# A change to a kernel

A Trainium2 kernel in Tile. Each change is traced through the code before it is run; then its result is given, and at the end why.

## The inputs

From the reference program:

~~~python
D_MODEL = 1024
BATCH = 1
SEQ = 128
DEPTH = 1
DEC_BATCH = 1
DEC_SEQ = 512
PAST_LEN = 256
GRID_W = 64
D_MIX = D_MODEL
D_RWKV = D_MIX // 2
HEAD_A = 64
N_HEADS_A = D_RWKV // HEAD_A
D_FNET = D_MIX // 4
N_FNET_GROUPS = 4
FNET_GW = D_FNET // N_FNET_GROUPS
D_POOL = D_MIX - D_RWKV - D_FNET
POOL_WINDOWS = (2, 4, 8, 16)
POOL_GW = D_POOL // len(POOL_WINDOWS)
DECAY_LORA = 64
AAA_LORA = 64
GATE_LORA = 128
N_DIR = 2
D_FF = 4 * D_MODEL
RMS_EPS = 1e-6
GN_EPS = 64e-5
R_OFF = 0
K_OFF = R_OFF + D_RWKV
V_OFF = K_OFF + D_RWKV
WD_OFF = V_OFF + D_RWKV
AD_OFF = WD_OFF + N_DIR * DECAY_LORA
GD_OFF = AD_OFF + N_DIR * AAA_LORA
SHIFT_END = GD_OFF + GATE_LORA
F_OFF = SHIFT_END
P_OFF = F_OFF + D_FNET
D_IN = P_OFF + D_POOL
kernel_name = "hybrid_rwkv7_fnet_pool_prefix_dit_step"
F32 = jnp.float32
_drawn_inputs = setup_inputs
def setup_inputs(seed: int = 0) -> dict:
    key = jax.random.key(seed)
    ks = jax.random.split(key, 32)
    nrm = lambda k, shape, s: jax.random.normal(k, shape, F32) * s
    D = D_MODEL
    return {
        "x_prompt": nrm(ks[0], (BATCH, SEQ, D), 1.0),
        "x_sample": nrm(ks[1], (DEC_BATCH, DEC_SEQ, D), 1.0),
        "state_wkv": nrm(ks[2], (DEC_BATCH, DEPTH, N_DIR, N_HEADS_A, HEAD_A, HEAD_A), 0.5),
        "c": nrm(ks[3], (DEC_BATCH, D), 1.0),
        "c_ctx": nrm(ks[4], (D,), 1.0),
        "w_ada": nrm(ks[5], (DEPTH, D, 6 * D), 0.5 * D ** -0.5),
        "b_ada": nrm(ks[6], (DEPTH, 6 * D), 0.02),
        "norm1_g": 1.0 + nrm(ks[7], (DEPTH, D), 0.05),
        "w_in": nrm(ks[8], (DEPTH, D, D_IN), D ** -0.5),
        "mu_shift": jax.random.uniform(ks[9], (DEPTH, SHIFT_END), F32),
        "w0": jax.random.uniform(ks[10], (DEPTH, N_DIR, D_RWKV), F32, -6.0, -1.0),
        "w_up": nrm(ks[11], (DEPTH, N_DIR, DECAY_LORA, D_RWKV), 0.1 * DECAY_LORA ** -0.5),
        "a0": nrm(ks[12], (DEPTH, N_DIR, D_RWKV), 0.1),
        "a_up": nrm(ks[13], (DEPTH, N_DIR, AAA_LORA, D_RWKV), 0.1 * AAA_LORA ** -0.5),
        "g_up": nrm(ks[14], (DEPTH, GATE_LORA, D_RWKV), GATE_LORA ** -0.5),
        "k_k": 0.85 + nrm(ks[15], (DEPTH, D_RWKV), 0.05),
        "k_a": 1.0 + nrm(ks[16], (DEPTH, D_RWKV), 0.05),
        "r_k": nrm(ks[17], (DEPTH, N_HEADS_A, HEAD_A), 0.1),
        "ln_x_w": 1.0 + nrm(ks[18], (DEPTH, D_RWKV), 0.05),
        "ln_x_b": nrm(ks[19], (DEPTH, D_RWKV), 0.02),
        "w_fnet": nrm(ks[20], (DEPTH, N_FNET_GROUPS, FNET_GW, FNET_GW), FNET_GW ** -0.5),
        "w_pool": nrm(ks[21], (DEPTH, len(POOL_WINDOWS), POOL_GW, POOL_GW), POOL_GW ** -0.5),
        "pool_scale": 1.0 + nrm(ks[22], (DEPTH, D_POOL), 0.05),
        "w_out": nrm(ks[23], (DEPTH, D_MIX, D), D_MIX ** -0.5),
        "norm2_g": 1.0 + nrm(ks[24], (DEPTH, D), 0.05),
        "w_ff1": nrm(ks[25], (DEPTH, D, D_FF), D ** -0.5),
        "w_ff2": nrm(ks[26], (DEPTH, D_FF, D), D_FF ** -0.5),
        "final_norm_g": 1.0 + nrm(ks[27], (D,), 0.05),
    }
def setup_inputs(seed=0):
    import zlib
    import numpy as np
    out = dict(_drawn_inputs(seed))
    spreads = {}
    factors = {'state_wkv': 6.341,
     'w_up': 6.604,
     'ln_x_w': 8.0,
     'ln_x_b': 48.388,
     'pool_scale': 8.0,
     'norm2_g': 4.065}
    for name, (base, spread) in spreads.items():
        noise = np.random.default_rng([zlib.crc32(name.encode()), seed]).standard_normal(out[name].shape)
        drawn = base * np.exp(spread * noise) if base else spread * noise
        out[name] = __import__('jax').numpy.asarray(drawn.astype(out[name].dtype))
    for name, factor in factors.items():
        out[name] = (out[name] * factor).astype(out[name].dtype)
    return out
~~~

## The kernel

This version passes the check below. Parts that the changes do not touch are left out, as marked.

~~~python
import itertools
import math
from contextlib import ExitStack
from types import SimpleNamespace
import numpy as np
import concourse.bass as bass
import concourse.bacc as bacc
import concourse.tile as tile
from concourse import mybir
from concourse.bass_utils import run_bass_kernel_spmd
F32 = mybir.dt.float32
F32R = mybir.dt.float32r
# ... lines 13 to 16 left out
P = 128
D = 1024
KB = 8
NP_ = 128
NS = 512
NT = NP_ + NS
# ... lines 23 to 25 left out
NJ = 4
# ... lines 27 to 51 left out
AH = 2
SLT = 1000000000
# ... lines 54 to 56 left out
EWO = 0
EPL = 1
# ... lines 59 to 70 left out
URG = 0.4
RB = 2
# ... lines 73 to 75 left out
MR = 0.15
# ... lines 77 to 81 left out
GE = 200.0
SCHED = ("BL", "BP", "MR", "GAP", "DGAP", "EPS", "DN", "LA", "UG", "URG", "BE", "GE", "SLT", "NB", "BN", "PB")
STAGES = [{"BL": 500.0, "LA": 2, "BP": 6000.0, "GE": 100.0}, {"BE": 200.0, "MR": 0, "GE": 200.0}, {"BP": 4000.0, "NB": 4, "EPS": 50.0}, {"UG": 4}]
LATS = dict(PP=0.0, PV=197.0, PS=197.0, PG=197.0, VP=110.0, VV=125.0, VS=130.0, VG=155.0, SP=100.0, SV=130.0, SS=60.0, SG=130.0,
            GP=80.0, GV=70.0, GS=70.0, GG=110.0)
SL = 0.5
WB = 3
NPAD = 1
FPO = 3
TA = 4
SR = 0.5
PR = 0.7
LA = 1
LT = 4
PW = 4
# ... lines 97 to 103 stand in the diff
ENGS = (mybir.EngineType.PE, mybir.EngineType.DVE, mybir.EngineType.Activation, mybir.EngineType.Pool)
LEVELS = (1, 2, 4, 8, 16, 32)
GROUPS = (((0, 1), (2, 3, 4, 5), (6, 7, 8, 9)), ((0, 1), (6, 7, 8, 9), (2, 3, 4, 5)))
PV = {}
_n = 0
for _name, _k in (("b_ada", 48), ("norm1_g", 8), ("mu_shift", 15), ("w0", 8), ("a0", 8), ("k_k", 4), ("k_a", 4),
                  ("r_k", 4), ("ln_x_w", 4), ("ln_x_b", 4), ("pool_scale", 2), ("norm2_g", 8)):
    PV[_name] = _n
    _n += _k
NPV = _n
def constants():
    f = np.float32
    c = {}
# ... lines 117 to 121 left out
    for i, m in enumerate(LEVELS):
        same = (s // (2 * m)) == (t // (2 * m))
# ... lines 124 to 132 left out
    def dft(n, scale):
        a = 2 * np.pi * ((np.arange(n)[:, None] * np.arange(n)[None, :]) % n) / n
        return np.cos(a) * scale, np.sin(a) * scale
# ... lines 136 to 153 left out
class Clock:
# ... lines 155 to 159 left out
    def __init__(self):
        self.free = dict.fromkeys("PVSGD", 0.0)
        self.done, self.used, self.slots = {}, {}, {}
        self.end = 0.0
    def cost(self, e, name, out, a, k):
# ... lines 165 to 174 left out
        if k.get("op") == ALU.pow:
# ... lines 176 to 178 left out
        if e == "V" and name in ("tensor_scalar", "scalar_tensor_tensor") and a[0].space != PSUM and len(a) < 4:
            return 68.0 + 0.52 * n
        if e == "G" and name != "tensor_tensor":
            return 160.0 + 0.83 * n
        return self.FIXED[e] + self.RATE[e] * n
    def tile(self, x):
        t = x.tensor
        n = t.name
        if n not in self.done:
            self.done[n] = self.used[n] = 0.0, "P"
            m = getattr(t, "tag_meta", None)
            if m is not None:
                q = self.slots.setdefault(t.cap_key, [])
                q.append(n)
                b = t.bufs or m.bufs
                if len(q) > b:
                    self.done[n] = self.used[q[-1 - b]]
        return n
    def note(self, e, name, out, a, k):
        rd = [self.tile(x) for x in list(a) + list(k.values()) if hasattr(x, "tensor")]
        outs = [self.tile(x) for x in (out, k.get("accum_out")) if x is not None]
        at = self.free["S" if e == "A" else e]
        for n in rd + outs:
            t, src = self.done[n]
            at = max(at, t + LATS.get(src + e, 100.0))
# ... lines 204 to 212 left out
        for n in outs:
            self.done[n] = t, e
        for n in rd + outs:
            self.used[n] = max(self.used[n], (t, e))
        if e not in "AD":
            self.end = max(self.end, t)
        return at, t
class Timed:
    def __init__(self, clock, key, eng):
        self.clock, self.key, self.eng = clock, key, eng
    def __getattr__(self, name):
        fn = getattr(self.eng, name)
        key = dict(S="A").get(self.key, "D") if name == "dma_start" else self.key
# ... lines 226 to 229 left out
class Task:
    def __init__(self, gen, clock, ready=0.0, **kw):
        self.gen, self.clock, self.ready, self.state = gen, clock, ready, None
        self.__dict__.update(kw)
    def step(self):
        c = self.clock
        c.end = self.ready
        self.state = next(self.gen, "end")
        self.ready = c.end + RD
        if isinstance(self.state, (int, float)):
            self.ready += self.state
        elif hasattr(self.state, "tensor"):
            self.ready = c.done[self.state.tensor.name][0] + RD
        return self.state != "end"
def build(nc, tc, T):
    es = ExitStack()
    DRAM = bass.MemoryType.DRAM
    clock = Clock()
    V = Timed(clock, "V", nc.vector)
    S = Timed(clock, "S", nc.scalar)
    G = Timed(clock, "G", nc.gpsimd)
    PE = Timed(clock, "P", nc.tensor)
    dma = Timed(clock, "D", nc.sync).dma_start
    mm = PE.matmul
    def pin(start):
        prev = {}
        for i in nc.cur_bb.bb.instructions[start:]:
            if i.engine in ENGS:
                if i.engine in prev:
                    tc.add_manual_dep(i, prev[i.engine], mybir.DependencyInfo(mybir.DependencyClass.NoSync, mybir.DependencyReason.DATA),
                                      reason="program order")
                prev[i.engine] = i.name
    cp = es.enter_context(tc.tile_pool(name="cp", bufs=1))
    wp = es.enter_context(tc.tile_pool(name="wp", bufs=WB))
    dp = es.enter_context(tc.tile_pool(name="dp", bufs=1, space=DRAM))
    psb = es.enter_context(tc.tile_pool(name="psb", bufs=8, space=PSUM))
    def pm():
        return psb.tile([P, 512], F32, tag="b", name="pb")
    ident = cp.tile([P, P], F32, name="ident")
    dma(ident[:], T["ident"])
    ccr = wp.tile([P, 4, P], F32, tag="raw", name="ccr", bufs=RB)[0:16, 0, :]
    dma(ccr, T["cc"])
    prr = wp.tile([P, 4, P], F32, tag="raw", name="prr", bufs=RB)[0:NPV, 0, :]
    dma(prr, T["params"])
    w_in = T["w_in"].rearrange("(kb p) n -> p kb n", p=P)
    w_out = T["w_out"].rearrange("(kb p) n -> p kb n", p=P)
    w_ff1 = T["w_ff1"].rearrange("(kb p) n -> p kb n", p=P)
    w_ff2 = T["w_ff2"].rearrange("(q kb p) n -> q p kb n", kb=KB, p=P)
    split_copy = [None]
    def order_after(i, before):
        tc.add_manual_dep(i, before.name, mybir.DependencyInfo(mybir.DependencyClass.NoSync, mybir.DependencyReason.DATA), reason="program order")
    def wsplit(src, c0, hf, lo_eng, raw=None, to=None):
        r = raw
        if r is None:
            r = wp.tile([P, 4, P], F32, tag="raw", name="raw", bufs=RB)
            dma(r[:], src[:, 4 * hf:4 * hf + 4, c0:c0 + P])
        hi, lo = to or [wp.tile([P, 4, P], F32R, tag=n, name=n) for n in ("whi", "wlo")]
        split_copy[0] = S.copy(hi[:], r[:]).ins
        lo_eng.tensor_tensor(lo[:], r[:], hi[:].bitcast(F32), op=ALU.subtract)
        return hi, lo
    def gemm_steps(pss, w, a, kb, first, last, extra=0):
        hi, lo = w
        ah, al = a
        k4 = kb % 4
        cols = (slice(0, HB), slice(HB, NT + extra))
        for h, cs in enumerate(cols):
            n = cs.stop - cs.start
            mm(pss[h][:, :n], hi[:, k4, :], ah[:, kb, cs], start=first, stop=False)
            yield
            mm(pss[h][:, :n], hi[:, k4, :], al[:, kb, cs], start=False, stop=False)
            yield
        for h, cs in enumerate(cols):
            mm(pss[h][:, :cs.stop - cs.start], lo[:, k4, :], ah[:, kb, cs], start=False, stop=last)
            if h == 0:
                yield
    def gemm_kb(*args):
        for _ in gemm_steps(*args):
            pass
    def gemm(src, c0, a, lo_eng, halves=(0, 1), extra=0):
        pss = [pm(), pm()]
        for n, hf in enumerate(halves):
            w = wsplit(src, c0, hf, lo_eng)
            for i in range(4):
                gemm_kb(pss, w, a, 4 * hf + i, n == 0 and i == 0, n == len(halves) - 1 and i == 3, extra)
        return pss
# ... lines 315 to 323 left out
    S.activation(sgm[:], cc[:], AF.Tanh, scale=0.5)
    V.tensor_scalar(sgm[:], sgm[:], 0.5, 0.5, op0=ALU.mult, op1=ALU.add)
    sil = cp.tile([P, KB, 32], F32, name="sil")
# ... lines 327 to 335 left out
    def ada_steps(ks, slots, nk, ahead, queue=None):
        todo = [(k, h, k2) for k in ks for h in range(2) for k2 in range(KB // nk)]
        place = {}
        def load(n):
            if queue is None and n < len(todo):
                k, h, k2 = todo[n]
                pool, tag, bufs = slots[n % len(slots)]
                place[n] = pool.tile([P, nk, 512], F32, tag=tag, name="wa", bufs=bufs)
                c0 = k * D + 512 * h
                dma(place[n][:], T["w_ada"][nk * k2 * P:nk * (k2 + 1) * P, c0:c0 + 512].rearrange("(a p) n -> p a n", p=P))
        for n in range(ahead):
            load(n)
        for n, (k, h, k2) in enumerate(todo):
            load(n + ahead)
            r = place.pop(n) if queue is None else queue.pop(0)
            yield r[:]
            if k2 == 0:
                ps = pm()
            for i in range(nk):
                kb = nk * k2 + i
                q = 32 * (kb % 4)
                mm(ps[q:q + 32, :], sil[:, kb, :], r[:, i, :], start=(kb < 4), stop=(kb >= 4), tile_position=(0, q))
            if k2 < KB // nk - 1:
                continue
            asb = wp.tile([P, 512], F32, tag="raw", name="asb", bufs=RB)
            V.tensor_copy(asb[:], ps[:])
            yield asb[:]
            ps2 = pm()
            for i in range(4):
                PE.transpose(ps2[:, i * P:(i + 1) * P], asb[:, i * P:(i + 1) * P], ident[:])
            ms = mod[:, 8 * k + 4 * h:8 * k + 4 * h + 4, :]
            V.tensor_reduce(ms, ps2[:].rearrange("p (n q c) -> p n c q", n=4, q=4)[:, :, 0:2, :], axis=mybir.AxisListType.X, op=ALU.add)
            V.tensor_tensor(ms, ms, pv("b_ada", 8 * k + 4 * h, 4).unsqueeze(2).broadcast_to([P, 4, 2]), op=ALU.add)
            yield
    def ada_load(pool, k, h, k2, tag):
        r = pool.tile([P, 2, 512], F32, tag=tag, name="wa")
        dma(r[:], T["w_ada"][2 * k2 * P:2 * (k2 + 1) * P, k * D + 512 * h:k * D + 512 * h + 512].rearrange("(a p) n -> p a n", p=P))
# ... lines 373 to 376 left out
    gs2 = cp.tile([P, 8, 2], F32, name="gs2")
# ... lines 378 to 380 left out
    SEG = ((0, slice(0, NP_)), (1, slice(NP_, NT)))
    HALF = [slice(h * HB, (h + 1) * HB) for h in range(2)]
    PCS = (slice(0, 512), slice(512, NT))
    mcs = ExitStack()
    mc = mcs.enter_context(tc.tile_pool(name="mc", bufs=1))
# ... lines 386 to 400 left out
    ap_ = acs.enter_context(tc.tile_pool(name="ap", bufs=1, side="right"))
    hh = ap_.tile([P, KB, NT + 2], F32R, name="hhi")
    hl = ap_.tile([P, KB, NT + 2], F32R, name="hlo")
    act1 = (hh, hl)
    pads = [ap_.tile([P, NT + 4], F32, name=f"pad{i}") for i in range(NPAD)]
    xin = [T["x_prompt"]] + [T["x_sample"][i * P:(i + 1) * P] for i in range(4)]
# ... lines 407 to 424 left out
    ycd = [dp.tile([P, NT], F32, name=f"ycd{i}") for i in range(8)]
    ukd = [[dp.tile([P, NT], F32, name=f"ukd{j}{i}") for i in range(3)] for j in range(NJ)]
    npad = [0]
    def evac(pss, pp, o=0, b=None):
        for (to, ps, cs, i) in ((0, 0, slice(0, NP_), 0), (NP_, 0, slice(NP_, HB), 1), (HB, 1, slice(0, HB), 1)):
# ... lines 430 to 432 left out
        if id(pss) not in biases:
# ... lines 434 to 447 left out
    def proj(pool, pss, mi, out, b=None):
        pp = padded(pool)
        evac(pss, pp, b=b)
# ... lines 451 to 464 left out
        at = clock.done[ps.tensor.name][0] + 197.0
# ... lines 466 to 472 left out
        for cs in PCS:
# ... lines 474 to 478 left out
    def fnet(fp):
# ... lines 480 to 499 left out
        def load(t):
            dss.append(fp.tile([P, 2 * H1], F32, tag="ds", name="ds", bufs=2))
            S.dma_start(dss[-1][:], T["dft_s"][t * P:(t + 1) * P, :])
# ... lines 503 to 537 left out
    def pool_mix(fp):
# ... lines 539 to 550 left out
        for pb in range(2):
# ... lines 552 to 556 left out
            def doubling(shape, n, src, sl, tag):
# ... lines 558 to 565 left out
                lo, hi = 0, n + 2 * hw
                prev, w = cur, 1
                while w < wmax:
                    prev, cur = cur, new()
                    l, r = (1, 0) if w == 1 else (w // 2, w // 2)
                    lo, hi = lo + l, hi - r
# ... lines 572 to 610 left out
        for cs in PCS:
# ... lines 612 to 617 left out
    def first():
        with tc.tile_pool(name="pq", bufs=1) as pq:
# ... lines 620 to 622 left out
            xt, wa, ws = [], [], {}
            atags = [f"wa{i % 4}" for i in range(8)] + ["x1", "x2", "x3", "x4", "wa0", "wa1", "wa2", "wa3"]
            def wload(b, hf):
                ws[b, hf] = wp.tile([P, 4, P], F32, tag="raw", name="raw", bufs=RB) if b >= NRAW else pq.tile([P, 4, P], F32, name=f"w{b}{hf}") if b < 3 else w3[:, hf]
                dma(ws[b, hf][:], w_in[:, 4 * hf:4 * hf + 4, early[b][0]:early[b][0] + P])
            def load(n=4):
                for _ in range(n):
                    wa.append(ada_load(pq, *todo.pop(0), atags.pop(0)))
# ... lines 631 to 653 left out
            ada = ada_steps((1, 0), None, 2, 0, wa)
# ... lines 655 to 657 left out
            ada = itertools.chain(ada, itertools.repeat("end"))
# ... lines 659 to 674 left out
            def scale(t, st):
# ... lines 676 to 709 left out
                asb = wp.tile([P, 512], F32, tag="raw", name="asb", bufs=RB)
# ... lines 711 to 738 left out
            order = [(0, 0), (1, 0), (2, 0), (0, 1), (1, 1), (2, 1), (3, 0), (3, 1), (4, 0), (4, 1)]
# ... lines 740 to 812 left out
    def begin(j, c=None):
# ... lines 814 to 826 left out
        sq = tmp("sq")
# ... lines 828 to 831 left out
        for cs, ps in rr:
# ... lines 833 to 864 left out
    ctx, slots, tokens = {}, [], []
    aux, preps, side, slow, slow2, gemms = queues = [[] for _ in range(6)]
    then = []
    late = {}
    def task(gen, ready=None, **kw):
        return Task(gen, clock, clock.end if ready is None else ready, **kw)
# ... lines 871 to 878 left out
    def in_rest():
# ... lines 880 to 882 left out
        loads = [(b[2], hf) for b in blocks for hf in range(2)]
        def load():
            if loads:
                c0, hf = loads.pop(0)
                return wsplit(w_in, c0, hf, G if EWI else V)
        w = load()
        for j, i, off, mi in blocks:
            pss = [pm(), pm()]
            for hf in range(2):
                for k4 in range(4):
                    if k4 == 1:
                        w2 = load()
# ... lines 895 to 898 left out
                w = w2
                if hf == 0:
                    yield w[1]
            while aux:
# ... lines 903 to 909 left out
            else:
# ... lines 911 to 913 left out
                def finish(j=j, i=i, mi=mi, pp=pp, u=u):
# ... lines 915 to 918 left out
                    if j == -1:
                        S.activation(sg[:], sg[:], AF.Tanh, scale=0.5)
                        V.tensor_scalar(sg[:], sg[:], 0.5, 0.5, op0=ALU.mult, op1=ALU.add)
                        late["sg"] = True
# ... lines 923 to 925 left out
                    if i == 2:
                        ready.add(j)
            aux.append(task(finish()))
            yield
    ready = {0}
    def prep(c, d, g, pool, out):
# ... lines 932 to 939 left out
        cs = slice(c0 * C, c0 * C + w)
        def gtmp(tag, bufs=1):
# ... lines 942 to 948 left out
        t0 = gtmp("t0")
        S.activation(t0, ps[:, 0:w], AF.Tanh, scale=0.5, bias=hw0[:, 4 * d + j:4 * d + j + 1])
# ... lines 951 to 954 left out
        S.activation(ta, ps[:, 0:w], AF.Tanh, scale=0.5, bias=hw0[:, 8 + 4 * d + j:8 + 4 * d + j + 1])
        if EPT:
            G.tensor_scalar(t0, t0, -0.5 * DECAY, -0.5 * DECAY, op0=ALU.mult, op1=ALU.add)
        else:
            V.tensor_scalar(t0, t0, -0.5 * DECAY, -0.5 * DECAY, op0=ALU.mult, op1=ALU.add)
        L = gtmp("t1")
        if d == 0:
            V.tensor_tensor_scan(L, rmask[:, 0:w], t0, 0.0, op0=ALU.mult, op1=ALU.add)
        else:
            V.tensor_tensor_scan(L[:, ::-1], rmask[:, 0:w], t0[:, ::-1], 0.0, op0=ALU.mult, op1=ALU.add)
# ... lines 965 to 968 left out
        if EKD:
            S.activation(kd, ta, AF.Identity, scale=hka[:, j:j + 1], bias=oka[:, j:j + 1])
# ... lines 971 to 974 left out
        IP = gtmp("t0")
        S.activation(IP, L, AF.Exp, scale=-1.0)
# ... lines 977 to 1001 left out
    def group(c, d, g, pool, own, pc, AR, BK):
# ... lines 1003 to 1009 left out
        cs = slice(c0 * C, c0 * C + w)
# ... lines 1011 to 1065 left out
        for li in range(1, len(LEVELS)):
# ... lines 1067 to 1076 left out
            if not last:
# ... lines 1078 to 1080 left out
                for i, R in enumerate(HR):
# ... lines 1082 to 1142 left out
        for ii, l in enumerate(range(n) if d == 0 else range(n - 1, -1, -1)):
            x = c[d]["x"]
            if not (g == 2 and ii == n - 1):
# ... lines 1146 to 1150 left out
                S.activation(xn[HR[1], 1, :], ps[HR[1], 0:C], AF.Copy, scale=pc[HR[1], l:l + 1])
# ... lines 1152 to 1155 left out
        if g == 0:
# ... lines 1157 to 1161 left out
            S.copy(so[:], ps[:, 0:C])
            dma(T["out_state"][d, P * j:P * j + P, :], so[:])
        y = c["y"]
        if c0 not in c["ydone"]:
            c["ydone"].add(c0)
            S.copy(y[:, cs], psy[:, 0:w])
        else:
            V.tensor_tensor(y[:, cs], psy[:, 0:w], y[:, cs], op=ALU.add)
    def post(c):
        j, y = c["j"], c["y"]
        pss = mm2(bones[:], y)
        yield
        for cs, ps in pss:
            V.scalar_tensor_tensor(y[:, cs], ps, -1.0 / C, y[:, cs], op0=ALU.mult, op1=ALU.add)
        yield
        sq = tmp("sq")
        S.activation(sq, y[:], AF.Square)
# ... lines 1179 to 1181 left out
        pss = yield from rsq_bcast(sq, ALU.mult, 1.0 / C, ALU.add, 64e-5)
        for cs, ps in pss:
            V.scalar_tensor_tensor(y[:, cs], y[:, cs], pv("ln_x_w", j), ps, op0=ALU.mult, op1=ALU.mult)
        bo = tmp("sq")
        pss = mm2(bones[:], kds)
        yield
        for cs, ps in pss:
            V.tensor_tensor(bo[:, cs], ps, c["v"][:, cs], op=ALU.mult)
        V.scalar_tensor_tensor(y[:], y[:], pv("ln_x_b", j), bo, op0=ALU.add, op1=ALU.add)
        while "sg" not in late:
            yield
        pss = mm2(gup[:, P * j:P * j + P], sg)
        yield
# ... lines 1195 to 1201 stand in the diff
        todo, left, active, prepared, begun = list(todo), {}, [], [], {0}
        chained = [0.0, 0.0]
        for j, g, d in todo:
            left[j] = left.get(j, 0) + 1
        spent = [0.0]
        used = [0.0, 0.0]
        late_g = False
        turn = 0
        t0 = max(clock.free.values())
        clock.free = dict.fromkeys(clock.free, t0)
        def one_prep(j, g, d):
            tok = tokens.pop(0)
            out = []
            yield from prep(ctx[j], d, g, tok, out)
            prepared.append((j, g, d, tok, out[0], clock.end))
        def gemm_step():
            t = clock.free["P"]
            n = next((n for n, x in enumerate(gemms) if hasattr(x.state, "tensor") and x.state.tensor.name.startswith("asb")), None)
            if n is None:
                n = next((n for n, x in enumerate(gemms) if x.ready <= t + 200.0), 0)
            if not gemms[n].step():
                gemms.pop(n)
            spent[0] += clock.free["P"] - t
        while todo or active or prepared or preps:
            q_ = stages[min(3, (total - len(todo)) // 6)]
            now = clock.free["P"]
            while todo and not preps and tokens and len(prepared) < q_.LA and todo[0][0] in ctx:
                j = todo[0][0]
                preps.append(task(one_prep(*todo.pop(0)), ctx[j]["at"]))
            for j in range(1, NJ):
                if j not in begun and j in ready and (j == 1 or j - 2 in done):
                    begun.add(j)
                    side.append(task(begin(j), now))
            while prepared and slots and len(active) < NW and "vt" in ctx[prepared[0][0]]:
                j, g, d, tok, ops, at = prepared.pop(0)
                sl = slots.pop(0)
                if fills:
                    fills.pop(0)()
                active.append(task(group(ctx[j], d, g, *sl, *ops), at, slot=sl, j=j, d=d, tok=tok))
            if then and all(t.state == "end" for t in tail) and not aux:
                then.pop(0)()
            urgent = [q for q in (side, aux) if q and not any(x[0] in ctx for x in todo) and todo]
            for n in range(q_.NB):
                now = clock.free["P"]
                busy = max(clock.free["V"], clock.free["S"])
                if preps and preps[0].ready <= now + q_.BE and busy <= now + (q_.BP if not prepared else q_.BL):
                    step(preps)
                    if not q_.PB:
                        break
                    continue
                if busy > now + (q_.BP if urgent else q_.BL if not n else q_.BN):
                    break
                turn += 1
                for q in (aux, side, slow, slow2) if turn % 2 else (aux, side, slow2, slow):
                    if q and q[0].ready <= now + q_.BE:
                        step(q)
                        break
                else:
                    break
            now = clock.free["P"]
            able = [a for n, a in enumerate(active) if not (a.state == "chain" and any(b.d == a.d for b in active[:n]))]
            for a in able:
                if a.state == "chain":
                    a.ready = max(a.ready, chained[a.d])
            ahead = sum(1 for x in todo if x[0] in ctx) + len(preps) + len(prepared)
            nxt = [x[0] for x in todo if x[0] not in ctx]
# ... lines 1268 to 1274 stand in the diff
                used[1] += clock.free["P"] - t
                continue
            if not able:
                live = [q for q in queues if q]
                if live:
                    q = min(live, key=lambda q: max(q[0].ready, now))
                    step(q)
                continue
            a = min(able, key=lambda a: max(a.ready, now + q_.EPS))
            gap = a.ready - now
            if gap > q_.GAP and gemms and min(x.ready for x in gemms) <= now + q_.GE:
                gemm_step()
                continue
            if gap > q_.DGAP:
                mm(pm()[:, 0:q_.DN], lm2[:, 0:P], lm2[:, 0:q_.DN], start=True, stop=True)
                if gap > 2 * q_.DGAP:
                    continue
            inner = a.state
            t = clock.free["P"]
            a.step()
            used[1] += clock.free["P"] - t
            if a.state == "chain":
                tokens.append(a.tok)
                slots.append(a.slot)
            if inner == "chain" or getattr(a, "inchain", False):
                a.inchain = True
                chained[a.d] = a.ready
            if a.state == "end":
                active.remove(a)
                left[a.j] -= 1
                if left[a.j] == 0:
                    def close(j=a.j):
                        yield from post(ctx[j])
                        done.add(j)
                    side.append(task(close()))
        while any(queues):
# ... lines 1311 to 1313 left out
    done = set()
    gemms.append(task(in_rest()))
    tail[0] = gemms[0]
    first()
    def open_slots(pool, n, tag, ptok, ntok):
        slots.extend((pool, x) for x in make_sets(pool, n, tag))
        tokens.extend([ptok] * ntok)
    pA = mcs.enter_context(tc.tile_pool(name="pA", bufs=3))
    open_slots(pA, 3, "a", mcs.enter_context(tc.tile_pool(name="qA", bufs=TA)), TA)
    def side_pool(name, fn):
        with tc.tile_pool(name=name, bufs=1, side="right") as fp:
            yield from fn(fp)
    def gated(out, ps, h, k, b, in1):
        if h == 0:
            V.scalar_tensor_tensor(out[:, 0:NP_], ps[:, 0:NP_], mcol(k, b, 0), in1[:, 0:NP_], op0=ALU.mult, op1=ALU.add)
# ... lines 1329 to 1386 stand in the diff
                yield x[:]
                ps = pm()
                for i in range(4):
# ... lines 1390 to 1401 stand in the diff
        tail[1] = task(pool_mix(fp2))
        slow.append(tail[0])
        slow2.append(tail[1])
    fps = ExitStack()
    def third():
        fps.close()
        slow.append(task(prepare_out()))
    if PIN:
        pin(0)
    start = len(nc.cur_bb.bb.instructions)
    then.extend([second, third])
    run_groups([(j, g, d) for j in range(NJ) for g in range(3) for d in range(2)])
    pin(start)
    gscale(gs2, 4, "norm2_g")
# ... lines 1416 to 1421 stand in the diff
    h2l = fo.tile([P, KB, NT + 2], F32R, name="h2l")
    rs = fo.tile([P, NT], F32, name="rs")
    ones = fo.tile([P, 1], F32, name="ones")
    G.memset(ones[:], 1.0)
    sh2 = mod[:, 24:32, :]
# ... lines 1427 to 1463 stand in the diff
        st = mo.tile([P, 10], F32, name="st2")
        V.tensor_scalar(st[:, 0:5], ps[:, 0:5], 1.0 / D, 1e-6, op0=ALU.mult, op1=ALU.add)
        G.tensor_tensor(st[:, 5:10], st[:, 0:5], half[:, 0:5], op=ALU.pow)
        ahead.append(gemm(w_ff1, P, (h2h, h2l), G, extra=2))
        A = mo.tile([P, 5, P], F32, name="rsb")
        V.tensor_copy(A[:], st[:, 5:10].unsqueeze(2).broadcast_to([P, 5, P]))
        for cs in PCS:
            ps = pm()
            for t in range(cs.start // P, cs.stop // P):
                PE.transpose(ps[:, t * P - cs.start:(t + 1) * P - cs.start], A[:, t, :], ident[:])
            S.copy(rs[:, cs], ps[:, 0:cs.stop - cs.start])
    ffp = es2.enter_context(tc.tile_pool(name="ffp", bufs=1, side="right"))
    fb = es2.enter_context(tc.tile_pool(name="fb", bufs=1, side="right"))
# ... lines 1477 to 1479 left out
    def operands(hp, kb):
        h2 = hp.tile([P, 2, NT], F32, tag="h2", name="h2")
        for k in range(2):
            b = kb + 4 * k
            V.tensor_tensor(h2[:, k, :], x1[:, b, :], rs[:], op=ALU.mult)
            yield
            for i, cs in SEG:
                S.activation(h2[:, k, cs], h2[:, k, cs], AF.Identity, scale=gs2[:, b, i:i + 1], bias=mod[:, 24 + b, i:i + 1])
# ... lines 1488 to 1492 left out
        for n, ((hi, lo), v) in enumerate(vals):
            yield
            S.copy(hi[:, kb, :], v)
            for m, i, x, y in sums:
                if m == n + 1:
                    V.tensor_tensor(t[:, i, :], x, y, op=ALU.subtract)
                    yield
            if low:
                low.pop()()
            low.append(lambda lo=lo, hi=hi, v=v: V.tensor_tensor(lo[:, kb, :], v, hi[:, kb, :].bitcast(F32), op=ALU.subtract))
        yield
        low.pop()()
        yield
    def stream(todo):
        halves = [(src, c0, hf, a, extra) for src, c0, a, extra in todo for hf in range(2)]
        ws = []
        for n in range(3):
            ws.append(wsplit(*halves[n][:3], G))
            yield
        for n, (src, c0, hf, a, extra) in enumerate(halves):
            if hf == 0:
                pss = [pm(), pm()]
            for i in range(4):
                gemm_kb(pss, ws[n], a, 4 * hf + i, hf + i == 0, hf == 1 and i == 3, extra)
            yield pss if hf else None
            if 3 <= n + 2 < len(halves):
                ws.append(wsplit(*halves[n + 2][:3], G))
    def stage(fw, pairs):
        todo = [(p, x) for p in pairs for x in ("11", "12", "s2", "s3", "s1", "s4", "22")]
        raws, sums, ready_w = {}, {}, []
        def load(p):
            if p in pairs:
                raws[p] = []
                for k in range(2):
                    r = fw.tile([P, 4, 2, P], F32, tag="rw", name="rw", bufs=4)
                    dma(r[:], w_ff1[:, 4 * k:4 * k + 4, 2 * p * P:2 * (p + 1) * P].rearrange("p k (f c) -> p k f c", f=2))
                    raws[p].append(r)
# ... lines 1530 to 1534 left out
        def prepare_sum(n):
# ... lines 1536 to 1538 left out
            if x == "11":
                load(p + 1)
            a11, a12, a21, a22 = blocks(p)
            if x == "s2":
                wsum(p, "s1", a21, a22, ALU.add)
                wsum(p, "s2", sums[p, "s1"][:], a11, ALU.subtract)
            elif x == "s3":
                wsum(p, "s3", a11, a21, ALU.subtract)
            elif x == "s4":
                wsum(p, "s4", a12, sums[p, "s2"][:], ALU.subtract)
        def prepare_hi(n):
# ... lines 1550 to 1553 left out
            hi = fw.tile([P, 4, P], F32R, tag="fhi", name="fhi", bufs=6)
            lo = fw.tile([P, 4, P], F32R, tag="flo", name="flo", bufs=6)
            S.copy(hi[:], w)
            if x[0] != "s":
                G.tensor_tensor(lo[:], w, hi[:].bitcast(F32), op=ALU.subtract)
            ready_w.append((hi, lo, w))
        def prepare_lo(n):
            if n < len(todo) and todo[n][1][0] == "s":
                hi, lo, w = ready_w[n - done_w[0]]
                V.tensor_tensor(lo[:], w, hi[:].bitcast(F32), op=ALU.subtract)
# ... lines 1564 to 1568 left out
        def square(f, h, p, ps):
            b = (2 * p + f) % KB
            S.activation(ps, ps, AF.Relu)
            S.activation(ps, ps, AF.Square)
            last[0] = S.copy(fh[:, b, HALF[h]], ps).ins
            later.append(lambda: V.tensor_tensor(fl[:, b, HALF[h]], ps, fh[:, b, HALF[h]].bitcast(F32), op=ALU.subtract))
        later = []
        def leave(p, x, ps):
            if x == "11":
                S.copy(new("p1"), ps)
# ... lines 1579 to 1592 left out
            else:
                V.tensor_tensor(ps, us["u3"][:], ps, op=ALU.subtract)
                square(1, 0, p, ps)
        rhs = {"11": B11, "12": B21, "s2": T2, "s3": T3, "s1": T1, "s4": B22, "22": T4}
        load(pairs[0])
# ... lines 1598 to 1605 left out
        for n, (p, x) in enumerate(todo):
            w, v = ready_w.pop(0), rhs[x]
# ... lines 1608 to 1625 left out
            if x == "22" and p % 4 == 3:
                while later:
                    later.pop(0)()
                leave(*out)
                out = None
                while later:
                    later.pop(0)()
                yield
    def first_square(pss, b):
# ... lines 1635 to 1638 left out
        for h, i, cs in ((0, 0, slice(0, NP_)), (0, 1, slice(NP_, HB)), (1, 1, slice(0, HB))):
            S.activation(pss[h][:, cs], pss[h][:, cs], AF.Relu, bias=sb[:, i:i + 1])
        for h in range(2):
            S.activation(pss[h][:, 0:HB], pss[h][:, 0:HB], AF.Square)
            S.copy(fh[:, b, HALF[h]], pss[h][:, 0:HB])
        yield
        for h in range(2):
            V.tensor_tensor(fl[:, b, HALF[h]], pss[h][:, 0:HB], fh[:, b, HALF[h]].bitcast(F32), op=ALU.subtract)
    def add_out(pss, b):
        for h in range(2):
            gated(x1[:, b, :], pss[h], h, 5, b, x1[:, b, :])
    seconds = {}
    def second(q):
        return [(w_ff2[q], c * P, (fh, fl), 0) for c in range(KB)]
# ... lines 1653 to 1657 left out
    fh = ffp.tile([P, KB, NT], F32R, tag="fh", name="fh")
    fl = ffp.tile([P, KB, NT], F32R, tag="fl", name="fl")
    hp = es3.enter_context(tc.tile_pool(name="hp", bufs=1))
    made = itertools.chain(*[operands(hp, kb) for kb in range(4)])
    left = []
    for b, pss in enumerate(ahead):
        left.append(first_square(pss, b))
    b = len(ahead)
    seconds[0] = stream([(w_ff1, c * P, (h2h, h2l), 2) for c in range(b, KB)] + second(0))
    for _ in range(3):
        next(seconds[0])
    while b < KB:
        pss = next(seconds[0])
        for f in list(left):
            if next(f, "end") == "end":
# ... lines 1673 to 1676 left out
        for _ in range(OPQ):
            next(made, None)
    for q in range(4):
        if q:
            fh = ffp.tile([P, KB, NT], F32R, tag="fh", name="fh")
            fl = ffp.tile([P, KB, NT], F32R, tag="fl", name="fl")
# ... lines 1683 to 1687 left out
        for pss in seconds[q]:
            for f in left:
                for _ in f:
# ... lines 1691 to 1698 left out
            if q == 0:
                for _ in range(OPQ):
                    next(made, None)
            if q == 0 and b == FWB and pss:
                for _ in made:
                    pass
                es3.close()
                fw = es3.enter_context(tc.tile_pool(name="fw", bufs=1))
# ... lines 1707 to 1710 left out
    es3.close()
    with tc.tile_pool(name="op", bufs=2) as op:
        gf = op.tile([P, D], F32, name="gf", bufs=1)
        dma(gf[:], T["final_g"].broadcast_to([P, D]))
        outs = [T["y_prompt"]] + [T["y_sample"][i * P:(i + 1) * P] for i in range(4)]
        parts = {}
        def part(t, q):
            if q == 0:
                parts[t] = [op.tile([P, 4], F32, tag="st3", name="st3", bufs=5)]
            ps = pm()
            for i in range(4):
                PE.transpose(ps[:, i * P:(i + 1) * P], x1[:, 4 * q + i, t * P:(t + 1) * P], ident[:])
            junk = op.tile([P, 512], F32, tag="junk", name="junk", bufs=1)
            S.activation(junk[:], ps[:], AF.Square, accum_out=parts[t][0][:, q:q + 1])
            parts[t].append(ps)
        def stats(t):
            st = parts[t][0]
# ... lines 1728 to 1730 left out
        def norm_out(t):
            st, *pss = parts.pop(t)
            o = op.tile([P, D], F32, tag="o", name="o", bufs=2)
            for q in range(2):
                qs = slice(q * 512, (q + 1) * 512)
                V.scalar_tensor_tensor(o[:, qs], pss[q][:], st[:, 3:4], gf[:, qs], op0=ALU.mult, op1=ALU.mult)
                if t > 2:
                    dma(outs[t][:, qs], o[:, qs])
            if t <= 2:
                dma(outs[t], o[:])
        old = [x[:].rearrange("p a b -> p (a b)")[:, 512 * i:512 * i + 512].rearrange("p (a b) -> p a b", a=4) for o in ops for x in o for i in range(2)]
        ws = {}
        for lo, hi in ((0, 384), (384, NT)):
            order = [(b, kb) for b in range(KB) for kb in range(KB)]
            if lo == 0:
                order[7:16] = [(1, kb) for kb in range(7)] + [(0, 7), (1, 7)]
            banks = {}
            for b, kb in order:
                if lo == 0 and kb % 4 == 0:
                    n = 2 * b + kb // 4
                    raw = None
                    if n >= WB:
                        raw = op.tile([P, 4, P], F32, tag="raw", name="raw", bufs=4)
                        dma(raw[:], w_ff2[3][:, kb:kb + 4, b * P:(b + 1) * P])
                    ws[b, kb // 4] = wsplit(w_ff2[3], b * P, kb // 4, V if WB <= n < WB + 5 else G, raw, to=None if n < WB else old[2 * (n - WB):2 * (n - WB) + 2])
                    if n >= WB:
                        order_after(split_copy[0], last[0])
                if kb == 0:
                    banks[b] = pm()[:, 0:hi - lo]
# ... lines 1760 to 1800 left out
def kernel(**inputs):
    arrays = layout(inputs)
    nc = bacc.Bacc("TRN2", target_bir_lowering=False, num_devices=1, dynamic_dma_scratch_size=1024)
    T = {}
    for k, v in arrays.items():
        T[k] = nc.dram_tensor(k, v.shape, mybir.dt.from_np(v.dtype), kind="ExternalInput").ap()
    for k, s in OUTS.items():
        T[k] = nc.dram_tensor(k, s, F32, kind="ExternalOutput").ap()
# ... lines 1809 to 1813 left out
~~~

## The check

Each version is built for the chip and then run in the instruction-level simulator with its race detector on. The run must end, and the outputs must be finite and agree with the reference within bounds. A version can fail by a data race, a semaphore race, a deadlock, NaN or inf, wrong values, a read of memory that it has not written, or a refusal by the build. The simulator fills memory that was never written with NaN and refuses most reads of bytes that still belong to an earlier tile. Tile gives a tile its slot at its first write; tiles of one tag take their slots in the order in which the code first writes them, while other ready work may be reordered; a deadlock over slots is found when the kernel is built.

## Change 1, to the kernel above

~~~diff
--- before.py
+++ after.py
@@ -97,7 +97,7 @@
 DB = 0.0
 DC = 0.5
 RS = 1024.0
-NOUT = 2
+GR = 0.0
 AHEAD = 4
 OPQ = 3
 FWB = 5
@@ -1195,7 +1195,12 @@
         for cs, ps in pss:
             V.tensor_tensor(y[:, cs], ps, y[:, cs], op=ALU.mult)
         yield
-        S.dma_start(ycd[j][:], y[:])
+        if j < NJ - 1:
+            S.dma_start(ycd[j][:], y[:])
+        else:
+            mh, ml = late["y3"]
+            S.copy(mh[:, 0, :], y[:])
+            V.tensor_tensor(ml[:, 0, :], y[:], mh[:, 0, :].bitcast(F32), op=ALU.subtract)
     def run_groups(todo):
         stages = [SimpleNamespace(**{**{k: globals()[k] for k in SCHED}, **x}) for x in STAGES]
         total = len(todo)
@@ -1268,7 +1273,11 @@
             was, late_g = late_g, bool(nxt) and nxt[0] not in ready and ahead <= q_.UG
             if late_g and not was:
                 used = [0.0, 0.0]
-            if gemms and (late_g and used[0] < q_.URG * used[1] or spent[0] < q_.MR * (now - t0)):
+            if "out" in late and "since" not in late:
+                late["since"] = now, spent[0]
+            since = late.get("since")
+            short = since and spent[0] - since[1] < GR * (now - since[0]) and min([x.ready for x in gemms], default=SLT) <= now + q_.GE
+            if gemms and (late_g and used[0] < q_.URG * used[1] or spent[0] < q_.MR * (now - t0) or short):
                 t = clock.free["P"]
                 gemm_step()
                 used[0] += clock.free["P"] - t
@@ -1329,58 +1338,65 @@
             V.scalar_tensor_tensor(out[:, NP_:HB], ps[:, NP_:HB], mcol(k, b, 1), in1[:, NP_:HB], op0=ALU.mult, op1=ALU.add)
         else:
             V.scalar_tensor_tensor(out[:, HB:NT], ps[:, 0:HB], mcol(k, b, 1), in1[:, HB:NT], op0=ALU.mult, op1=ALU.add)
-    def out_first():
-        parts = [(b, k) for b in range(KB) for k in range(2)]
-        def load(n):
-            if n < len(parts):
-                b, k = parts[n]
-                if k == 0:
-                    return wsplit(w_out, b * P, 1, G if EWO else V)
+    def out_part(r0, nk, m):
+        def load(b):
+            if b < KB:
                 r = wp.tile([P, 4, P], F32, tag="raw", name="raw", bufs=RB)
-                dma(r[:, 0:NOUT], w_out[:, 0:NOUT, b * P:(b + 1) * P])
+                dma(r[:, 0:nk], w_out[:, r0:r0 + nk, b * P:(b + 1) * P])
                 hi, lo = [wp.tile([P, 4, P], F32R, tag=n, name=n) for n in ("whi", "wlo")]
-                S.copy(hi[:, 0:NOUT], r[:, 0:NOUT])
-                (G if EWO else V).tensor_tensor(lo[:, 0:NOUT], r[:, 0:NOUT], hi[:, 0:NOUT].bitcast(F32), op=ALU.subtract)
+                S.copy(hi[:, 0:nk], r[:, 0:nk])
+                (G if EWO else V).tensor_tensor(lo[:, 0:nk], r[:, 0:nk], hi[:, 0:nk].bitcast(F32), op=ALU.subtract)
                 return hi, lo
         w = load(0)
-        for n, (b, k) in enumerate(parts):
-            if k == 0:
-                pss = [pm(), pm()]
-            mh, ml = late["m"][k]
-            for k4 in range(NOUT if k else 4):
+        for b in range(KB):
+            pss = [pm(), pm()]
+            for k4 in range(nk):
                 if k4 == 1:
-                    w2 = load(n + 1)
-                for _ in gemm_steps(pss, w, (mh, ml), k4, k == 0 and k4 == 0, k == 1 and k4 == NOUT - 1):
+                    w2 = load(b + 1)
+                for _ in gemm_steps(pss, w, m, k4, k4 == 0, k4 == nk - 1):
                     yield w[1]
                 yield w[1]
             w = w2
-            if k:
-                for h in range(2):
-                    gated(late["x1"][:, b, :], pss[h], h, 2, b, late["x1"][:, b, :])
-    es2 = ExitStack()
+            for h in range(2):
+                gated(late["x1"][:, b, :], pss[h], h, 2, b, late["x1"][:, b, :])
+    def out_last():
+        late["w"] = []
+        while late["ada"].state != "end":
+            yield 500
+        for n in range(2):
+            r = wp.tile([P, 4, P], F32, tag="raw", name="raw", bufs=RB)
+            dma(r[:], w_out[:, 3, 512 * n:512 * (n + 1)].rearrange("p (b c) -> p b c", c=P))
+            yield r[:]
+            late["w"].append(wsplit(None, 0, 0, V, r, [wp.tile([P, 4, P], F32R, tag="whi", name="whi"),
+                                                       aw[0].tile([P, 4, P], F32R, tag="wa", name="w3l", bufs=AH)]))
+            yield
+    ra, aw = [], []
+    def mixed(n):
+        return [ra[0].tile([P, 4, NT], F32R, tag="m" + x, name="m" + x)[:, 0:n, :] for x in "hl"]
     def prepare_out():
         rx = es2.enter_context(tc.tile_pool(name="rx", bufs=1, side="right"))
-        ra = mcs.enter_context(tc.tile_pool(name="ra", bufs=1, side="right"))
+        ra.append(es3.enter_context(tc.tile_pool(name="ra", bufs=1, side="right")))
         x1 = late["x1"] = rx.tile([P, KB, NT], F32, name="x1")
-        late["m"] = [[ra.tile([P, n, NT], F32R, name=f"m{n}{x}") for x in "hl"] for n in (4, NOUT)]
-        order = [(0, kb, 4 + kb) for kb in range(4)] + [(1, kb, kb) for kb in range(NOUT)]
-        loads = [ycd[c][:] for _, _, c in order] + [x[:, 512 * q:512 * q + 512] for x in xin for q in range(2)]
+        late["y3"] = [ra[0].tile([P, 1, NT], F32R, name=f"y3{x}") for x in "hl"]
         place = []
-        def load():
+        def load(loads):
             if loads:
                 src = loads.pop(0)
-                place.append(ra.tile([P, NT], F32, tag="xq", name="xq", bufs=2))
+                place.append(ra[0].tile([P, NT], F32, tag="xq", name="xq", bufs=2))
                 S.dma_start(place[-1][:, 0:src.shape[1]], src)
-        load()
-        load()
-        for m, kb, _ in order:
-            mh, ml = late["m"][m]
-            yc = place.pop(0)[:, 0:NT]
-            yield yc
-            S.copy(mh[:, kb, :], yc)
-            (G if EPL else V).tensor_tensor(ml[:, kb, :], yc, mh[:, kb, :].bitcast(F32), op=ALU.subtract)
-            yield
-            load()
+        def take(m, n, loads):
+            for kb in range(n):
+                yc = place.pop(0)[:]
+                yield yc
+                S.copy(m[0][:, kb, :], yc)
+                (G if EPL else V).tensor_tensor(m[1][:, kb, :], yc, m[0][:, kb, :].bitcast(F32), op=ALU.subtract)
+                yield
+                load(loads)
+        loads = [ycd[c][:] for c in range(4, 8)] + [x[:, 512 * q:512 * q + 512] for x in xin for q in range(2)]
+        load(loads)
+        load(loads)
+        m = mixed(4)
+        yield from take(m, 4, loads)
         for t in range(5):
             for q in range(2):
                 x = place.pop(0)
@@ -1390,12 +1406,28 @@
                     PE.transpose(ps[:, i * P:(i + 1) * P], x[:, i * P:(i + 1) * P], ident[:])
                 yield
                 S.copy(x1[:, 4 * q:4 * q + 4, t * P:(t + 1) * P], ps[:].rearrange("p (a b) -> p a b", a=4))
-                load()
-        gemms.insert(0, task(out_first()))
+                load(loads)
+        for r0, nk in ((4, 4), (0, 3)):
+            if r0 == 0:
+                while 2 not in done:
+                    yield 1000
+                loads = [ycd[c][:] for c in range(3)]
+                load(loads)
+                load(loads)
+                m = mixed(3)
+                yield from take(m, 3, loads)
+            late["out"] = True
+            part = task(out_part(r0, nk, m))
+            gemms.insert(0, part)
+            while part.state != "end":
+                yield 500
+        yield from out_last()
+    es2, es3 = ExitStack(), ExitStack()
     def second():
         acs.close()
-        aw = es2.enter_context(tc.tile_pool(name="aw", bufs=1, side="right"))
-        gemms.append(task(ada_steps((2, 4, 3, 5), [(aw, "wa", AH)], 1, AH)))
+        aw.append(es2.enter_context(tc.tile_pool(name="aw", bufs=1, side="right")))
+        late["ada"] = task(ada_steps((2, 4, 3, 5), [(aw[0], "wa", AH)], 1, AH))
+        gemms.append(late["ada"])
         fp = fps.enter_context(tc.tile_pool(name="fp", bufs=1, side="right"))
         fp2 = fps.enter_context(tc.tile_pool(name="fp2", bufs=1, side="right"))
         tail[0] = task(fnet(fp))
@@ -1416,6 +1448,7 @@
     mcs.close()
     x1 = late["x1"]
     QW = 4 * HB
+    es4 = es3
     es3 = ExitStack()
     fo = es3.enter_context(tc.tile_pool(name="fo", bufs=1))
     h2h = fo.tile([P, KB, NT + 2], F32R, name="h2h")
@@ -1427,37 +1460,32 @@
     S.copy(h2h[:, :, NT:NT + 2], sh2)
     V.tensor_tensor(h2l[:, :, NT:NT + 2], sh2, h2h[:, :, NT:NT + 2].bitcast(F32), op=ALU.subtract)
     with tc.tile_pool(name="mo", bufs=1) as mo:
-        mh = mo.tile([P, 4, NT], F32R, name="mh2")
-        ml = mo.tile([P, 4, NT], F32R, name="ml2")
-        NR = 4 - NOUT
-        for kb in range(NR):
-            yc = mo.tile([P, NT], F32, tag="yc", name="yc2", bufs=4)
-            dma(yc[:], ycd[NOUT + kb][:])
-            S.copy(mh[:, kb, :], yc[:])
-            V.tensor_tensor(ml[:, kb, :], yc[:], mh[:, kb, :].bitcast(F32), op=ALU.subtract)
         ssq = mo.tile([P, NT], F32, name="ssq")
-        for b in range(KB):
-            r = wp.tile([P, 4, P], F32, tag="raw", name="raw", bufs=RB)
-            dma(r[:, 0:NR], w_out[:, NOUT:4, b * P:(b + 1) * P])
-            whi, wlo = [wp.tile([P, 4, P], F32R, tag=n, name=n) for n in ("whi", "wlo")]
-            S.copy(whi[:, 0:NR], r[:, 0:NR])
-            G.tensor_tensor(wlo[:, 0:NR], r[:, 0:NR], whi[:, 0:NR].bitcast(F32), op=ALU.subtract)
-            pss = [pm(), pm()]
-            for kb in range(NR):
-                gemm_kb(pss, (whi, wlo), (mh, ml), kb, kb == 0, kb == NR - 1)
-            xb = x1[:, b, :]
-            for h in range(2):
-                gated(xb, pss[h], h, 2, b, xb)
-            for i, cs in SEG:
-                S.activation(h2h[:, b, cs], xb[:, cs], AF.Copy, scale=gs2[:, b, i:i + 1])
-                V.scalar_tensor_tensor(h2l[:, b, cs], xb[:, cs], gs2[:, b, i:i + 1], h2h[:, b, cs].bitcast(F32), op0=ALU.mult, op1=ALU.subtract)
-            if b == 0:
-                S.activation(ssq[:], xb, AF.Square)
-            else:
-                sq = mo.tile([P, NT], F32, tag="sq", name="sq", bufs=2)
-                S.activation(sq[:], xb, AF.Square)
-                G.tensor_tensor(ssq[:], ssq[:], sq[:], op=ALU.add)
-        ahead = [gemm(w_ff1, 0, (h2h, h2l), G, extra=2)]
+        wf = [wsplit(w_ff1, 0, 0, G)]
+        pf = [pm(), pm()]
+        for b in range(KB + 1):
+            if b < KB:
+                pss = [pm(), pm()]
+                whi, wlo = [x[:, b % 4:b % 4 + 1, :] for x in late["w"][b // 4]]
+                gemm_kb(pss, (whi, wlo), late["y3"], 0, True, True)
+                xb = x1[:, b, :]
+                for h in range(2):
+                    gated(xb, pss[h], h, 2, b, xb)
+                for i, cs in SEG:
+                    S.activation(h2h[:, b, cs], xb[:, cs], AF.Copy, scale=gs2[:, b, i:i + 1])
+                    V.scalar_tensor_tensor(h2l[:, b, cs], xb[:, cs], gs2[:, b, i:i + 1], h2h[:, b, cs].bitcast(F32), op0=ALU.mult, op1=ALU.subtract)
+                if b == 0:
+                    S.activation(ssq[:], xb, AF.Square)
+                else:
+                    sq = mo.tile([P, NT], F32, tag="sq", name="sq", bufs=2)
+                    S.activation(sq[:], xb, AF.Square)
+                    G.tensor_tensor(ssq[:], ssq[:], sq[:], op=ALU.add)
+            if b == 4:
+                wf.append(wsplit(w_ff1, 0, 1, G))
+            if b:
+                gemm_kb(pf, wf[(b - 1) // 4], (h2h, h2l), b - 1, b == 1, b == KB, 2)
+        es4.close()
+        ahead = [pf]
         ps = pm()
         for t in range(5):
             mm(ps[:, t:t + 1], ssq[:, t * P:(t + 1) * P], ones[:], start=True, stop=True)
~~~

### Trace

1. The diff in order.
   - `NOUT` goes and `GR = 0.0` arrives.
   - `post` for j = 3 writes two SBUF tiles `late["y3"]` instead of `ycd[3]`.
   - `run_groups` gains `since`/`short`.
   - `out_first` becomes `out_part(r0, nk, m)`, using tags `raw`, `whi`, `wlo` and two PSUM banks per block.
   - `out_last` puts w_out row block 3 in two `whi` slots and two `wa` slots.
   - `prepare_out` opens `ra` in a first `es3`, reuses tags `mh`/`ml`, and waits on `done`.
   - `second` exposes `aw` and `late["ada"]`.
   - The tail keeps the first stack as `es4`, drops `mh2`, `ml2` and `yc2`, and interleaves block 0 of w_ff1 in banks `pf`.

2. Does `short` alter the schedule or fail in Python? With no `"out"` in `late`, `since` is None and `short` is None, which is falsy in the `or`. Afterwards the test is `spent[0] - since[1] < 0.0`. `spent[0]` only grows by `clock.free["P"] - t`, so it is False. `min([...], default=SLT)` covers an empty list, so the hunk is inert.

3. Coverage of w_out. Part one has r0 = 4, nk = 4: `w_out[:, 4:8]` against `ycd[4..7]`. Part two has r0 = 0, nk = 3: `w_out[:, 0:3]` against `ycd[0..2]`. The remainder is row block 3 against y of j = 3. In `out_last`, n = 0 loads columns 0 to 511 and n = 1 loads 512 to 1023. The tail takes `late["w"][b // 4]` at `b % 4`, so b = 5 gives tile 1, slice 1, columns 640 to 767, which is 5·128. All eight blocks are used once, and `x1` starts from the transposed inputs before part one is queued.

4. `out_part` trips. `gemm_steps(pss, w, m, k4, k4 == 0, k4 == nk - 1)` starts each bank at k4 = 0 and stops at k4 = 3 or 2. `load(b + 1)` runs at k4 = 1, reached for both sizes, and returns None at b = 7. With nk = 3 only `hi[:, 0:3]` and `lo[:, 0:3]` are written, and only k4 = 0, 1, 2 are read. No stale slice is touched.

5. The input queue `place`. Stage one has 4 + 10 = 14 loads, two issued ahead. `take` pops 4 and issues 4; the ten x trips pop 10 and issue the last 8. `place` is then empty. Stage two issues 2, pops 3 and issues 1. `xq` has bufs=2 and at most two are outstanding. The x loads fill 512 columns and the transposes read `x[:, i * P:(i + 1) * P]` for i under 4.

6. Second use of `mh`/`ml`, bufs=1. Could part two overwrite operands that part one still reads? `while part.state != "end"` holds until every part-one matmul is issued, and the new tile's first write in `take` waits for release of the old. No earlier PE work waits on that later copy, so no cycle forms.

7. Are `ycd[0..2]` written before `take` reads them? `while 2 not in done` guards 2, since `done.add(j)` follows `post`. For 0, `begin(2)` needs `j - 2 in done`. For 1, `able` withholds a chain behind an earlier group of the same direction, so j = 1 finishes its groups first; its `close` is queued first in `side`, where `q[0]` is served. Tile orders the DRAM write against the read.

8. `late["y3"]` existing before `post` of j = 3. `prepare_out` creates it before its first yield, but only after `third` runs. `third` requires `fnet` and `pool_mix` to have ended. If j = 3 closed earlier, a KeyError would end the build. The order comes from the modelled clock, and left-out lines decide it. `second` is released once `in_rest` ends and j = 3 needs `ready`, also from `in_rest`, plus six groups and the many yields of `post`. The early order is likely but not proven.

9. Gate columns for part one: `gated(..., 2, b, ...)` reads `mod` for k = 2. The ada task starts in `second` with k = 2 first, 16 trips; the part is inserted ahead of it only after `fnet`, `pool_mix`, and 14 staged loads rather than 16. The start is slightly earlier than before. If k = 2 were unfinished, unwritten `mod` would be read. It has the whole span between `second` and `third` plus the staging, so this remains a small residue.

10. Polling loops. `yield 500` makes `self.ready = c.end + RD + 500`, with `c.end` first set to the old ready, so each poll advances modelled time. The awaited part sits in `gemms`, the awaited `post` in `side`, and ada in `gemms`; none waits for `prepare_out`. No generator cycle exists.

11. `whi` slots, bufs 3. `in_rest` ended before `second`, both parts end before `out_last`, and ada uses no `whi`. `late["w"]` takes two slots and `wf[0]` the third. `wf[1]` is written at b = 4, after the code has issued the b = 0 to 3 matmuls, the last readers of `late["w"][0]`. Those matmuls need nothing from `wf[1]`: b = 4 runs `pf` with `wf[(4 - 1) // 4]`, which is `wf[0]`, and b = 5 is the first user of `wf[1]`. The slot wait resolves.

12. `wa` slots, AH = 2. `out_last` waits for `late["ada"].state` to be "end", so all ada tiles have had their last read. Each `wa` tile is 1·512·4 = 2048 bytes, and `w3l` is 4·128·4 = 2048 bytes. The pool `aw` lives in `es2`, beyond the loop.

13. PSUM in the tail. `pf` keeps two of 8 banks from b = 1 to b = 8, with 320 and 322 fp32 columns, below the 512 of a bank. Each `pss` adds two, released by `gated`. The two open groups are in different tiles, hence different banks, so `start` of one cannot clear bits of the other; the Trainium skill's PSUM page confines the clear to the written bank and quadrants. `pf` at b reads `h2h[:, b - 1]`, written the trip before, and the two extra columns come from `sh2`. `start` holds at b = 1 and `stop` at b = 8.

14. Space. `ra` was 20480 + 10240 + 5120 = 35840 bytes and is now 20480 + 5120 + 5120 = 30720. In the tail `ra` stays alive, adding 30720, while `mh2`, `ml2` and four `yc2` leave, 10240 + 10240 + 10240 = 30720. The tail total is unchanged.

15. Pool lifetimes. `prepare_out` reads `es3` while the first stack is bound; `es4 = es3` saves it before rebinding. The right side stacks `aw`, `rx`, `ra`; `es4.close()` removes the top one before `ffp` opens, after the last `y3` matmul in the code. `mo` and `fo` are on the default side, so closing `ra` inside `mo` does not break that side's nesting.

16. New operands. `S.copy(mh[:, 0, :], y[:])` and the V subtraction are SBUF to SBUF, starting at partition 0. Tile supplies the wait between the copy and the subtraction. `y` lives until `mcs.close()`, after `run_groups`. `ycd[3]` now has neither writer nor printed reader.

17. Weighing. No certain fault was found. The riskiest new access is `mh, ml = late["y3"]` in `post`, closed in all but timing by `late["y3"] = [...]` standing before the first yield of `prepare_out`. The slot handover at `if b == 4` closes by its readers being b = 0 to 3. The forecast is a pass, with the remaining risk in the modelled order of tasks.

Verdict before the run: it passes the check (chance of passing: 77 in 100).

### Result

The version passed the check.

## Why change 1 passed

A near version deadlocked:

~~~text
DeadlockException: Deadlock detected!
Tile wa_9560 (needed by I-9561, InstDMACopy from kernel.py::228) is waiting for a slot of tag 'wa' (without tag= or offset=, a tile's tag is its name) of pool 'aw' (bufs=2); all of that tag's slots are held by w3l_9551, wa_9555.
If the tiles on a line above must be live at the same time, raise bufs= for their tag or give some of them another tag.
  line 1829, in kernel: with tile.TileContext(nc) as tc:
~~~

From that version to this one:

~~~diff
--- before.py
+++ after.py
@@ -98,5 +98,5 @@
 DC = 0.5
 RS = 1024.0
-NOUT = 2
+GR = 0.0
 AHEAD = 4
 OPQ = 3
@@ -1274,5 +1274,9 @@
             if late_g and not was:
                 used = [0.0, 0.0]
-            if gemms and (late_g and used[0] < q_.URG * used[1] or spent[0] < q_.MR * (now - t0)):
+            if "out" in late and "since" not in late:
+                late["since"] = now, spent[0]
+            since = late.get("since")
+            short = since and spent[0] - since[1] < GR * (now - since[0]) and min([x.ready for x in gemms], default=SLT) <= now + q_.GE
+            if gemms and (late_g and used[0] < q_.URG * used[1] or spent[0] < q_.MR * (now - t0) or short):
                 t = clock.free["P"]
                 gemm_step()
@@ -1358,4 +1362,6 @@
     def out_last():
         late["w"] = []
+        while late["ada"].state != "end":
+            yield 500
         for n in range(2):
             r = wp.tile([P, 4, P], F32, tag="raw", name="raw", bufs=RB)
@@ -1411,4 +1417,5 @@
                 m = mixed(3)
                 yield from take(m, 3, loads)
+            late["out"] = True
             part = task(out_part(r0, nk, m))
             gemms.insert(0, part)
@@ -1420,5 +1427,6 @@
         acs.close()
         aw.append(es2.enter_context(tc.tile_pool(name="aw", bufs=1, side="right")))
-        gemms.append(task(ada_steps((2, 4, 3, 5), [(aw[0], "wa", AH)], 1, AH)))
+        late["ada"] = task(ada_steps((2, 4, 3, 5), [(aw[0], "wa", AH)], 1, AH))
+        gemms.append(late["ada"])
         fp = fps.enter_context(tc.tile_pool(name="fp", bufs=1, side="right"))
         fp2 = fps.enter_context(tc.tile_pool(name="fp2", bufs=1, side="right"))
~~~

It could most easily have broken at the borrowed slots of tag `wa`. `out_last` allocates two long-lived tiles there, `aw[0].tile([P, 4, P], F32R, tag="wa", name="w3l", bufs=AH)`, with AH = 2. They are read only in the tail, by `gemm_kb(pss, (whi, wlo), late["y3"], 0, True, True)`, so they hold both slots until after `run_groups`. The ada task cycles its loads through the same two slots.

`while late["ada"].state != "end": yield 500` keeps it right: every ada tile has been allocated and its matmuls issued before the first `w3l`, so each `w3l` waits only on earlier work.

The near version lacks that loop and the handle `late["ada"]`. Its message shows a `wa` DMA waiting while both slots of `aw` are held by `w3l_9551` and `wa_9555`: ada was still loading when `w3l` took a slot. With one slot pinned to the tail and ada prefetching AH = 2 tiles ahead, the next load could only get the slot of `wa_9555`, and the work that would free that slot could not run; the message does not name what held that work back (the loads themselves go out on `nc.sync`, which `ENGS` leaves out of the pinned order). The rule comes from the message: a tile that waits for a slot of a tag, while no holder of that tag's slots can be released before it, is a deadlock at build; full slots alone are not, since ada normally fills both. `GR = 0.0` makes the `short` hunk inert.

On a chip. No chip run of this version is shown, and a pass in the simulator leaves that open.

The trace in hindsight. Step 12 decided it: `out_last` waits for ada's end, so no ada load follows a `w3l`. Step 10 is the complement: polling advances and ada waits for nothing in `prepare_out`. Recounted: 14 loads, 2048 bytes per `wa` tile (one row block of 512 fp32) and per `w3l`, and 30720 bytes for `ra` now and for the buffers removed from the tail all hold.

Step 8 rested on left-out lines and the modelled clock, step 9 on a guess about ada's progress; the pass settles both for this build, since a missing `y3` would stop it and an unwritten `mod` would be refused. Step 7's order of j = 1 before j = 2 was argued partly from unprinted lines; the pass leaves it likely.

To carry over. When long-lived tiles borrow a tag that another task still rotates through, check that the task's last allocation comes before the first borrowed tile, by an explicit wait and not by timing.
